# A change to a kernel

A Trainium2 kernel in raw Bass. Each change is traced through the code before it is run; then its result is given, and at the end why.

## The inputs

From the reference program:

~~~python
D_MODEL = 1024
BATCH = 1
SEQ = 256
DEPTH = 2
HEAD_DIM = 64
N_HEADS = D_MODEL // HEAD_DIM
A_HEADS = 4
B_HEADS = 6
C_HEADS = N_HEADS - A_HEADS - B_HEADS
A_WIDTH = A_HEADS * HEAD_DIM
B_WIDTH = B_HEADS * HEAD_DIM
C_WIDTH = C_HEADS * HEAD_DIM
A_QK_DIM = HEAD_DIM // 2
ROPE_THETA = 500000.0
ROPE_FRACTION = 4
DILATED_BRANCHES = ((128, 1), (512, 4), (2048, 16))
DENSE_Q_BLOCK = 128
MOBA_BLOCK = 256
MOBA_TOP_K = 3
MOBA_Q_CHUNK = 16
MEM_LEN = 256
MEM_HEADS = 4
MEM_HEAD_DIM = 64
MEM_WIDTH = MEM_HEADS * MEM_HEAD_DIM
D_FF = 2816
NORM_EPS = 1e-6
NEG_INF = -1e30
POS_OFFSET_MAX = 4096
kernel_name = "hymba_style_diff_dilated_moba_macaron"
_drawn_inputs = setup_inputs
def setup_inputs(seed: int = 0) -> dict:
    key = jax.random.key(seed)
    ks = iter(jax.random.split(key, 40))
    L, D, F = DEPTH, D_MODEL, D_FF
    def nrm(shape, fan_in):
        return jax.random.normal(next(ks), shape, jnp.float32) * fan_in ** -0.5
    def gain(shape):
        return 1.0 + 0.01 * jax.random.normal(next(ks), shape, jnp.float32)
    x = jax.random.normal(next(ks), (BATCH, SEQ, D), jnp.float32)
    mem = jax.random.normal(next(ks), (BATCH, MEM_LEN, D), jnp.float32)
    positions = (jnp.arange(SEQ, dtype=jnp.int32)[None, :]
                 + jax.random.randint(next(ks), (BATCH, 1), 0, POS_OFFSET_MAX, dtype=jnp.int32))
    return {
        "x": x,
        "mem": mem,
        "positions": positions,
        "ffn1_norm": gain((L, D)),
        "ffn1_w_gate": nrm((L, D, F), D),
        "ffn1_w_up": nrm((L, D, F), D),
        "ffn1_w_down": nrm((L, F, D), F),
        "mix_norm": gain((L, D)),
        "w_in": nrm((L, D, 3 * D), D),
        "w_out": nrm((L, D, D), D),
        "diff_lambda_q1": 0.1 * jax.random.normal(next(ks), (L, A_QK_DIM), jnp.float32),
        "diff_lambda_k1": 0.1 * jax.random.normal(next(ks), (L, A_QK_DIM), jnp.float32),
        "diff_lambda_q2": 0.1 * jax.random.normal(next(ks), (L, A_QK_DIM), jnp.float32),
        "diff_lambda_k2": 0.1 * jax.random.normal(next(ks), (L, A_QK_DIM), jnp.float32),
        "diff_subln": gain((L, HEAD_DIM)),
        "memq_norm": gain((L, D)),
        "memkv_norm": gain((L, D)),
        "mem_w_q": nrm((L, D, MEM_WIDTH), D),
        "mem_w_kv": nrm((L, D, 2 * MEM_WIDTH), D),
        "mem_w_o": nrm((L, MEM_WIDTH, D), MEM_WIDTH),
        "ffn2_norm": gain((L, D)),
        "ffn2_w_gate": nrm((L, D, F), D),
        "ffn2_w_up": nrm((L, D, F), D),
        "ffn2_w_down": nrm((L, F, D), F),
        "final_norm": gain((D,)),
    }
def setup_inputs(seed=0):
    import zlib
    import numpy as np
    out = dict(_drawn_inputs(seed))
    spreads = {}
    factors = {'ffn1_norm': 8.0,
     'mix_norm': 5.772,
     'diff_subln': 34.508,
     'memq_norm': 8.0,
     'memkv_norm': 8.0,
     'ffn2_norm': 8.0,
     'final_norm': 32.618}
    for name, (base, spread) in spreads.items():
        noise = np.random.default_rng([zlib.crc32(name.encode()), seed]).standard_normal(out[name].shape)
        drawn = base * np.exp(spread * noise) if base else spread * noise
        out[name] = __import__('jax').numpy.asarray(drawn.astype(out[name].dtype))
    for name, factor in factors.items():
        out[name] = (out[name] * factor).astype(out[name].dtype)
    return out
~~~

## The kernel

This version passes the check below. Parts that the changes do not touch are left out, as marked.

~~~python
import math
from contextlib import ExitStack
import numpy as np
import concourse.bass as bass
from concourse import mybir
F32 = mybir.dt.float32
F32R = mybir.dt.float32r
BF16 = mybir.dt.bfloat16
I32 = mybir.dt.int32
ALU = mybir.AluOpType
ACT = mybir.ActivationFunctionType
AX = mybir.AxisListType
P = 128
D = 1024
SEQ = 256
MEM = 256
DEPTH = 2
FF = 2816
HD = 64
A_HEADS, B_HEADS, C_HEADS = 4, 6, 6
A_MAP = HD // 2
MEM_HEADS = 4
# ... lines 23 to 27 left out
TT = SEQ // P
KC = D // P
PIECE = 1024
RING = 6
RAW = 3
STEPS = FF // 256
HALF = 512
AQ, AK, AV = 0, 256, 512
BQ, BK, BV = 768, 1152, 1536
CQ, CK, CV = 1920, 2304, 2688
BLOCKS = 3 * D // HALF
PLACES = 6
P_FFN = 6 * STEPS
P_MID = 40
P_FFN2 = P_FFN + P_MID
P_LAYER = P_FFN2 + P_FFN
# ... lines 44 to 51 stand in the diff
N_PARAMS = 1 + TT + 4 + 1
N_GAINS = 5
K_CAUSAL, K_DILATED, K_ZERO, K_ID, K_ONE, K_FREQ = 0, 384, 768, 1024, 1152, 1280
K_COLS = K_FREQ + NF
def shape_constants():
    out = np.zeros((P, K_COLS), np.float32)
    for tile, first, keys in ((0, 0, 128), (1, 128, 256)):
        delta = (tile * P + np.arange(P))[:, None] - np.arange(keys)[None, :]
        count = np.zeros(delta.shape)
# ... lines 61 to 63 left out
        out[:, K_DILATED + first:K_DILATED + first + keys] = np.where(
            count > 0, math.sqrt(HD) * np.log(np.maximum(count, 1)), NEG)
    out[:, K_ID:K_ID + P] = np.eye(P)
    out[:, K_ONE:K_ONE + P] = 1.0
    theta = np.float32(ROPE_THETA)
    for at, rot in ((0, ROT), (ROT // 2, ROT_A)):
# ... lines 70 to 93 stand in the diff
        heads = heads_of(group)
        for i in range(len(heads) + 3):
            out = []
            if i < len(heads):
                out.append(("scores", heads[i]))
            if 0 <= i - 2 < len(heads):
# ... lines 100 to 107 stand in the diff
    def put(*parts):
        for x in parts:
            ev.extend(x if isinstance(x, list) else [x])
    def gain(*chunks):
        return [("mem_gain", kc) for kc in chunks]
    def qk(*pairs):
        return [("turn_qk", p) for p in pairs]
# ... lines 115 to 118 left out
    else:
        put(("in", (1, 1)), ("in", (1, 2)), ("in", (1, 3)), ("in", (2, 0)))
    put(("store_in", 1), ("rotate", "a"), gain(0, 1), ("in", (2, 1)), gain(2, 3), ("in", (2, 2)), qk(0, 1),
        gain(4, 5), ("in", (2, 3)), next(a), gain(6, 7), ("in", (3, 0)), ("store_in", 2), next(a))
    for j in range(1, 4):
        put(("in", (3, j)), next(a))
    put(("in", (4, 0)), ("store_in", 3), ("rotate", "b"), next(a), ("in", (4, 1)), next(a), ("in", (4, 2)), qk(2, 3),
        ("in", (4, 3)), next(b), ("in", (5, 0)), ("store_in", 4), qk(4), next(b))
# ... lines 127 to 146 stand in the diff
        heads, part = {}, []
# ... lines 148 to 163 stand in the diff
                count[what] += 1
            part.append((what, arg, n))
        assert piece == layer * P_LAYER + P_FFN2
        layers.append(part)
    return layers, count
def decoder_trunk(nc, t, constants, out):
    layers, count = number_events()
    with ExitStack() as ctx:
        def sb(name, shape, dt=F32):
            return ctx.enter_context(nc.sbuf_tensor(name, shape, dt))
        def sem(name):
            return ctx.enter_context(nc.semaphore(name))
# ... lines 176 to 179 left out
        c_hi = sb("c_hi", [P, KC, SEQ], F32R)
        c_lo = sb("c_lo", [P, KC, SEQ], F32R)
# ... lines 182 to 184 left out
        mem_k = sb("mem_k", [P, 2, MEM])
        mem_q = sb("mem_q", [P, 2, SEQ])
        mem_v = sb("mem_v", [P, TT, MEM_HEADS * HD])
        qkv = sb("qkv", [P, TT, 3 * D])
        qk_cols = sb("qk_cols", [P, 16, SEQ])
        mixed = sb("mixed", [P, TT, D])
        x_in = qkv[:, :, 0:D]
        mem_rows = qkv[:, :, 2 * D:3 * D]
        out_rows = qkv[:, :, 0:D]
        squares = mixed[:, :, :].rearrange("p t (k n) -> p (t k) n", n=SEQ)
# ... lines 195 to 202 stand in the diff
        rot_1 = sb("rot_1", [P, TT, 2 * B_HEADS * ROT])
        rot_2 = sb("rot_2", [P, TT, 2 * B_HEADS * ROT])
        gate = sb("gate", [P, HALF])
# ... lines 206 to 218 left out
        lam = sb("lam", [P, 4, DEPTH, 2])
# ... lines 220 to 224 left out
        sin_h = sb("sin_h", [P, TT, ROT])
        cos_a = sb("cos_a", [P, TT, ROT_A])
        sin_a = sb("sin_a", [P, TT, ROT_A])
# ... lines 228 to 234 stand in the diff
        gains_loaded = sem("gains_loaded")
        x_loaded = [sem(f"x_loaded{i}") for i in range(2)]
        mem_loaded = sem("mem_loaded")
# ... lines 238 to 240 left out
        pieces_used = sem("pieces_used")
# ... lines 242 to 266 left out
        mixed_turned = sem("mixed_turned")
        cols_rounded = sem("cols_rounded")
        cols_split = sem("cols_split")
# ... lines 270 to 275 left out
        rows0_stored = sem("rows0_stored")
        rows1_stored = sem("rows1_stored")
# ... lines 278 to 280 left out
        mem_k_stored = sem("mem_k_stored")
        mem_v_stored = sem("mem_v_stored")
        mem_q_stored = sem("mem_q_stored")
# ... lines 284 to 290 stand in the diff
        mixed_stored = sem("mixed_stored")
        final_loaded = sem("final_loaded")
        out_turned = sem("out_turned")
# ... lines 294 to 297 left out
        def raw(view):
            return view.bitcast(F32)
        def gain_col(layer, which, kc):
            at = (which * DEPTH + layer) * KC + kc
# ... lines 302 to 309 left out
        def last_piece(layer, what, arg):
            return next(n["piece"] for w, a, n in layers[layer] if w == what and a == arg) + 1
        def end_piece(stage):
            layer, which = stage // STAGES, stage % STAGES
            if which == 2:
                return last_piece(layer, "out", KC - 1)
            return layer * P_LAYER + (0, P_FFN, None, P_FFN2)[which]
        def ready_quarter(stage, p):
            if stage == 0:
                return x_turned, p + 1
# ... lines 320 to 325 stand in the diff
            return gain_rows[at:at + DEPTH * KC, :], t[name].rearrange("l (k p) -> (l k) p", p=P)
        owner = {n["map"] + j: n["head"] for part in layers for what, arg, n in part
                 if what == "scores" for j in range(len(arg.maps))}
        place_free = {m: owner[m - PLACES] + 1 for m in owner if m >= PLACES}
        n_heads = count["head"]
        block = ctx.enter_context(nc.Block())
        @block.sync
        def _(sp):
            def load_piece(n, i, source):
                slot = n % RAW
                if n >= RAW:
                    sp.wait_ge(pieces_split, n - RAW + 1 + RING * i)
                sp.dma_start(w_raw[:, slot, :].rearrange("p (k n) -> p k n", n=source.shape[-1]),
                             source).then_inc(weights_loaded[slot], 16)
# ... lines 340 to 391 left out
            sp.wait_ge(applied, n_heads)
# ... lines 393 to 400 left out
        def _(pool):
            count = [0]
            def link(ins):
                count[0] += 1
                ins.then_inc(pool_done, 1)
                pool.wait_ge(pool_done, count[0])
            def load(to, source, signal=params_loaded):
                pool.dma_start(to, source).then_inc(signal, 16)
# ... lines 409 to 418 left out
            def add_squares(stage):
                for p in range(4):
                    pool.wait_ge(x_squared, 4 * stage + p + 1)
                    pool.tensor_tensor(squares[:, 2 * p, :], squares[:, 2 * p, :], squares[:, 2 * p + 1, :],
                                       ALU.add).then_inc(squares_added, 1)
            for layer in range(DEPTH):
                add_squares(STAGES * layer)
                add_squares(STAGES * layer + 1)
                for what, arg, n in layers[layer]:
# ... lines 428 to 431 left out
                    first, heads, wide, rot, cos, sin, blocks = {
# ... lines 433 to 437 left out
                    pool.wait_ge(rows0_stored, layer * BLOCKS + blocks)
                    pool.wait_ge(rows1_stored, layer * BLOCKS + blocks)
# ... lines 440 to 455 left out
        def _(act):
            def prepare(n, i=0, start=False):
                if isinstance(n, int) and not RING <= n < PIECES and not (n < RING and start):
                    return
                slot = n % RING
                act.wait_ge(weights_loaded[n % RAW], 16 * (n // RAW + 1) + 16 * (RING // RAW) * i)
                if n >= RING:
                    act.wait_ge(pieces_used, n - RING + 1 + RING * i)
                act.activation(w_hi[:, slot, :], w_raw[:, n % RAW, :], ACT.Copy).then_inc(pieces_rounded, 1)
# ... lines 465 to 467 left out
            def columns(stage):
                for p in range(4):
                    act.wait_ge(x_updated, 4 * stage + p + 1)
                    if stage < LAST_STAGE:
                        for kc in (2 * p, 2 * p + 1):
                            act.activation(c_hi[:, kc, :], x_cols[:, kc, :], ACT.Copy,
                                           scale=stage_gain(stage, kc)).then_inc(cols_rounded, 1)
# ... lines 475 to 478 left out
            def ffn(f):
# ... lines 480 to 484 left out
                def round_hidden(s, i=0, used=None, to=h_hi):
                    act.wait_ge(hidden_ready, s + 1 + i)
                    if used is not None:
                        act.wait_ge(pieces_used, used + RING * i)
                    act.activation(to[:, :], hidden[:, :], ACT.Copy).then_inc(hidden_rounded, 1)
                ahead(base - 2, 4)
                act.wait_ge(rms_spread, f + 1)
                act.activation(rms_cols[:, :], bank[6][:, 0:SEQ], ACT.Copy).then_inc(rms_cols_ready, 1)
# ... lines 493 to 507 left out
            def middle(layer):
                done = layer * P_LAYER + P_FFN - 2
                for what, arg, n in layers[layer]:
# ... lines 511 to 513 left out
                    if what == "store_in":
                        b = arg
                        act.wait_ge(rms_ready, STAGES * layer + 2)
                        act.wait_ge(pieces_used, last_piece(layer, "in", (b, 3)))
                        act.activation(qkv[:, 0, b * HALF:(b + 1) * HALF], bank[(2 * b) % 4][:, :], ACT.Copy,
                                       scale=rms[:, 3, 0:1]).then_inc(rows0_stored, 1)
                    elif what == "store_k":
                        act.wait_ge(pieces_used, last_piece(layer, "mem_k", 1))
                        act.activation(mem_k[:, :, :], bank[MEM_K][:, :].rearrange("p (k n) -> p k n", k=2),
                                       ACT.Copy).then_inc(mem_k_stored, 1)
                    elif what == "store_q":
                        act.wait_ge(pieces_used, last_piece(layer, "mem_q", 1))
                        act.activation(mem_q[:, :, :], bank[MEM_Q][:, :].rearrange("p (k n) -> p k n", k=2),
                                       ACT.Copy).then_inc(mem_q_stored, 1)
                    elif what == "tables":
# ... lines 529 to 531 left out
                        act.activation(lam[:, 1, :, :], lam[:, 0, :, :], ACT.Exp).then_inc(lambdas_exp, 1)
# ... lines 533 to 538 left out
                    elif what == "turn_mem":
                        act.wait_ge(mem_turned, arg + 1)
                        act.activation(mem_cols[:, 2 * arg:2 * arg + 2, :],
                                       bank[4 + arg % 2][:, :].rearrange("p (k n) -> p k n", k=2),
                                       ACT.Copy).then_inc(mem_cols_ready, 1)
                    elif what == "mem_gain":
                        if arg == 0:
                            act.wait_ge(mem_cols_ready, 4)
                        act.activation(m_hi[:, arg, :], mem_cols[:, arg, :], ACT.Copy,
                                       scale=gain_col(layer, 3, arg)).then_inc(mem_rounded, 1)
                    elif what == "turn_qk":
                        act.wait_ge(qk_turned, n["turn_qk"] + 1)
                        act.activation(qk_cols[:, 2 * arg:2 * arg + 2, :],
# ... lines 552 to 562 stand in the diff
                        for j in range(len(arg.maps)):
                            m = n["map"] + j
                            wide = (128, 256) if arg.group != "m" else (256, 256)
                            act.wait_ge(masked, m + 1)
# ... lines 567 to 575 stand in the diff
                            last.then_inc(exped, 1)
            act.dma_start(const[:, K_ID:K_COLS], constants[:, K_ID:K_COLS]).then_inc(identity_loaded, 16)
            for which in range(2, 5):
                act.dma_start(*gain_load(which)).then_inc(gains_loaded, 16)
            act.wait_ge(gains_turned, 1)
            act.activation(gains[:, :], bank[7][:, 0:10 * KC], ACT.Copy).then_inc(gains_ready, 1)
# ... lines 582 to 596 left out
            for half in range(2):
                at = slice(half * HALF, (half + 1) * HALF)
# ... lines 599 to 601 left out
        def _(dve):
            count = [0]
            def link(ins):
                count[0] += 1
                ins.then_inc(vector_done, 1)
                dve.wait_ge(vector_done, count[0])
            def prepare(n, i=0, start=False):
                if isinstance(n, int) and not RING <= n < PIECES and not (n < RING and start):
                    return
                slot = n % RING
                dve.wait_ge(pieces_rounded, n + 1 + RING * i)
                dve.tensor_tensor(w_lo[:, slot, :], w_raw[:, n % RAW, :], raw(w_hi[:, slot, :]),
                                  ALU.subtract).then_inc(pieces_split, 1)
# ... lines 615 to 633 left out
            def spread(f):
                dve.tensor_scalar(diag[:, 0, :], ident, rms[:, 3, 0:1], None, ALU.mult)
                dve.tensor_scalar(diag[:, 1, :], ident, rms[:, 3, 1:2], None, ALU.mult).then_inc(diag_ready, 1)
            def residual(stage, first=None):
                for p in range(5):
                    if p < 4:
# ... lines 640 to 642 left out
                        if stage:
                            dve.tensor_tensor(x, b, x, ALU.add).then_inc(x_updated, 1)
                        else:
                            dve.tensor_copy(x, b).then_inc(x_updated, 1)
                    if p and first is not None:
# ... lines 648 to 651 left out
                        for k in (2 * q, 2 * q + 1):
                            dve.wait_ge(cols_rounded, first + k + 1)
                            dve.scalar_tensor_tensor(c_lo[:, k, :], x_cols[:, k, :], stage_gain(stage, k),
                                                     raw(c_hi[:, k, :]), ALU.mult,
                                                     ALU.subtract).then_inc(cols_split, 1)
                        if stage == 0 and q < RAW:
                            prepare(q, start=True)
            def ffn(f):
                base = ffn_piece(f)
                s0 = f * STEPS
                def scale_gate(s, used, i=0):
                    dve.wait_ge(pieces_used, used + RING * i)
                    dve.tensor_tensor(gate[:, :].rearrange("p (c n) -> p c n", c=2),
                                      bank[GATE][:, :].rearrange("p (c n) -> p c n", c=2),
                                      rms_cols[:, :].unsqueeze(1).broadcast_to([P, 2, SEQ]),
                                      ALU.mult).then_inc(gates_scaled, 1)
                def multiply(s, used, i=0):
                    dve.wait_ge(gates_active, s + 1 + i)
                    dve.scalar_tensor_tensor(gate[:, :].rearrange("p (c n) -> p c n", c=2),
                                             gate[:, :].rearrange("p (c n) -> p c n", c=2), 0.5,
                                             rms_cols[:, :].unsqueeze(1).broadcast_to([P, 2, SEQ]),
                                             ALU.mult, ALU.mult).then_inc(gates_weighted, 1)
                    dve.wait_ge(pieces_used, used + RING * i)
                    dve.wait_ge(gates_weighted, s + 1 + i)
                    dve.tensor_tensor(hidden[:, :], bank[UP][:, :], gate[:, :], ALU.mult).then_inc(hidden_ready, 1)
                def split_hidden(s, i=0, hi=h_hi, lo=h_lo):
                    dve.wait_ge(hidden_rounded, s + 1 + i)
                    dve.tensor_tensor(lo[:, :], hidden[:, :], raw(hi[:, :]),
                                      ALU.subtract).then_inc(hidden_split, 1)
# ... lines 681 to 698 left out
                scale_gate(s0 + STEPS - 1, n + 2)
                ahead(n, 3)
                multiply(s0 + STEPS - 1, n + 4)
# ... lines 702 to 708 stand in the diff
                link(dve.tensor_reduce(rms_a[:, 0, :], sq_a[:, :, :, :].rearrange("p t h d -> p (t h) d"),
                                       AX.X, ALU.add))
                rsqrt(rms_a[:, 3, :], rms_a[:, 0, :], rms_a[:, 0, :], rms_a[:, 2, :], HD, None)
                flat = out_a[:, :, :, :].rearrange("p t h d -> p (t h) d")
                factor = rms_a[:, 3, :].unsqueeze(2).broadcast_to([P, TT * A_HEADS, HD])
                link(dve.tensor_tensor(flat, flat, factor, ALU.mult))
                g = subln[:, layer, :].unsqueeze(1).broadcast_to([P, A_HEADS, HD])
                for tt in range(TT):
                    last = dve.tensor_tensor(mixed[:, tt, 0:A_HEADS * HD].rearrange("p (h d) -> p h d", d=HD),
                                             out_a[:, tt, :, :], g, ALU.mult)
                last.then_inc(mixed_stored, 1)
            def middle(layer):
                done = layer * P_LAYER + P_FFN - 2
                for what, arg, n in layers[layer]:
# ... lines 723 to 725 left out
                    if what == "store_in":
                        b = arg
                        dve.wait_ge(pieces_used, last_piece(layer, "in", (b, 3)))
                        dve.tensor_scalar(qkv[:, 1, b * HALF:(b + 1) * HALF], bank[(2 * b + 1) % 4][:, :],
                                          rms[:, 3, 1:2], None, ALU.mult).then_inc(rows1_stored, 1)
                    elif what == "store_v":
                        dve.wait_ge(pieces_used, last_piece(layer, "mem_v", 1))
                        dve.tensor_copy(mem_v[:, :, :], bank[MEM_V][:, :].rearrange("p (k n) -> p k n", k=2))\
                           .then_inc(mem_v_stored, 1)
# ... lines 735 to 745 left out
                    elif what == "mem_gain":
                        dve.wait_ge(mem_rounded, layer * KC + arg + 1)
                        dve.scalar_tensor_tensor(m_lo[:, arg, :], mem_cols[:, arg, :], gain_col(layer, 3, arg),
                                                 raw(m_hi[:, arg, :]), ALU.mult, ALU.subtract).then_inc(mem_split, 1)
                    elif what == "norm":
                        norm(STAGES * layer + arg)
                        if arg == 2:
                            link(dve.tensor_scalar(rms_scaled[:, :], rms[:, 3, :], -HD ** -0.5, None, ALU.mult))
# ... lines 754 to 765 stand in the diff
                            dve.wait_ge(scored, m + 1)
                            if m >= PLACES:
                                dve.wait_ge(probs_turned, place_free[m])
                            wide = (128, 256) if arg.group != "m" else (256, 256)
                            at = 0
                            for tt in range(TT):
                                if arg.group == "m":
                                    mask, scale = const[:, K_ZERO:K_ZERO + 256], rms_scaled[:, tt:tt + 1]
                                else:
                                    mask = const[:, arg.mask + at:arg.mask + at + wide[tt]]
# ... lines 776 to 781 left out
                    elif what == "turn":
                        h = n["head"]
                        dve.wait_ge(probs_turned, h + 1)
                        if h >= 2:
# ... lines 786 to 819 stand in the diff
                freq = const[:, K_FREQ:K_FREQ + NF]
                for tt in range(TT):
                    for part in range(2):
                        last = dve.tensor_scalar(angle[:, 0, part, tt, :], freq, pos_f[:, tt:tt + 1], None, ALU.mult)
# ... lines 824 to 879 left out
            for half in range(2):
                dve.wait_ge(out_turned, half + 1)
                at = slice(half * HALF, (half + 1) * HALF)
# ... lines 883 to 888 left out
            for half in range(2):
                at = slice(half * HALF, (half + 1) * HALF)
                dve.tensor_scalar(out_rows[:, 1, at], out_rows[:, 1, at], rms[:, 3, 1:2], None,
                                  ALU.mult).then_inc(out1_ready, 1)
        @block.tensor
        def _(pe):
            reader = {}
            def claim(b):
                if b in reader:
                    pe.wait_ge(*reader[b])
# ... lines 899 to 907 left out
            def signal(ins, c, closing):
                if c == KC - 1:
                    ins.then_inc(pieces_used, 1)
# ... lines 911 to 924 left out
            def ffn(f, cols_at):
                base = ffn_piece(f)
                s0 = f * STEPS
                def columns(n, b, i=0, wait_cols=False, halves=(0, 1)):
                    for half in halves:
                        slot = (n + half) % RING
                        pe.wait_ge(pieces_split, n + half + 1 + RING * i)
                        for k in range(4):
                            kc = 4 * half + k
                            if wait_cols:
                                pe.wait_ge(cols_split, cols_at + kc + 1)
                            for fc in range(2):
                                at = k * 256 + fc * P
# ... lines 938 to 940 left out
                        last.then_inc(pieces_used, 1)
                def down(n, s, first, final, i=0, hi=h_hi, lo=h_lo):
# ... lines 943 to 946 left out
                    for half in range(2):
                        slot = (n + half) % RING
                        pe.wait_ge(pieces_split, n + half + 1 + RING * i)
                        for c in range(KC):
                            at = c % 2 * SEQ
# ... lines 952 to 983 left out
            def half_product(n, half, b, lhs, rhs, ready):
# ... lines 985 to 991 left out
                last.then_inc(pieces_used, 1)
            def full_product(n, kc, first, final):
                pe.wait_ge(pieces_split, n + 1)
                for c in range(KC):
                    if first and c % 2 == 0:
                        claim(c // 2)
                    at = c % 2 * SEQ
# ... lines 999 to 1001 left out
            def middle(layer):
                c0 = layer * T_LAYER
                for what, arg, n in layers[layer]:
                    if what == "in":
# ... lines 1006 to 1008 left out
                        for k in range(2):
                            if b == 0:
                                pe.wait_ge(cols_split, c0 + T_MIX + 2 * j + k + 1)
# ... lines 1012 to 1017 left out
                        last.then_inc(pieces_used, 1)
# ... lines 1019 to 1023 left out
                    elif what == "turn_mem":
# ... lines 1025 to 1027 left out
                        for k in range(2):
                            for tt in range(TT):
                                at = k * 256 + tt * P
# ... lines 1031 to 1034 left out
                    elif what == "mem_k":
                        slot = n["piece"] % RING
                        if arg == 0:
                            claim(MEM_K)
                        half_product(n["piece"], arg, MEM_K, lambda k, kc, j: w(slot, k * 256 + j * P, k * 256 + (j + 1) * P),
                                     lambda k, kc, j: (m_hi[:, kc, :], m_lo[:, kc, :]),
                                     lambda kc: (mem_split, layer * KC + kc + 1))
                        reader[MEM_K] = (mem_k_stored, layer + 1)
# ... lines 1043 to 1054 stand in the diff
                            claim(MEM_Q)
                        half_product(n["piece"], arg, MEM_Q, lambda k, kc, j: w(slot, k * 256 + j * P, k * 256 + (j + 1) * P),
                                     lambda k, kc, j: col(kc, 0, SEQ),
# ... lines 1058 to 1081 stand in the diff
                        claim(b)
                        for k in range(2):
                            blk = 2 * arg + k
                            first = blk * P if blk < 4 else (BQ + (blk - 4) * P if blk < 10 else CQ + (blk - 10) * P)
                            for tt in range(TT):
                                at = k * 256 + tt * P
# ... lines 1088 to 1090 left out
                    elif what == "scores":
# ... lines 1092 to 1095 left out
                        elif not mem:
                            pe.wait_ge(qk_stored, layer * 8 + max(kb for _, kb, _, _ in arg.maps) // 2 + 1)
                        for j, (qb, kb, p0, ps) in enumerate(arg.maps):
# ... lines 1099 to 1101 left out
                            at = 0
                            for tt in range(TT):
                                keys = 256 if mem else (tt + 1) * P
                                q, k = (mem_q, mem_k) if mem else (qk_cols, qk_cols)
                                last = pe.matmul(bank[b][:, at:at + keys], q[p0:p0 + ps, qb, tt * P:(tt + 1) * P],
                                                 k[p0:p0 + ps, kb, 0:keys], start=True, stop=True)
                                at += keys
                            last.then_inc(scored, 1)
# ... lines 1110 to 1149 stand in the diff
                    pe.wait_ge(gains_loaded, 16 * N_GAINS)
                    pe.transpose(bank[7][:, 0:10 * KC], gain_rows[:, :], const[0:10 * KC, K_ID:K_ID + 10 * KC])\
                      .then_inc(gains_turned, 1)
                    reader[7] = (gains_ready, 1)
                pe.wait_ge(x_loaded[p // 2], 16)
                for k in range(2):
                    for tt in range(TT):
                        at = k * 256 + tt * P
# ... lines 1158 to 1184 left out
def kernel(**inputs):
# ... lines 1186 to 1189 left out
    def add(name, a):
# ... lines 1191 to 1199 left out
~~~

## The check

Each version is built for the chip and then run in the instruction-level simulator with its race detector on. The run must end, and the outputs must be finite and agree with the reference within bounds. A version can fail by a data race, a semaphore race, a deadlock, NaN or inf, wrong values, a read of memory that it has not written, or a refusal by the build. The simulator fills memory that was never written with NaN and refuses most reads of bytes that still belong to an earlier tile.

## Change 1, to the kernel above

~~~diff
--- before.py
+++ after.py
@@ -44,8 +44,6 @@
 PIECES = DEPTH * P_LAYER
 STAGES = 4
 LAST_STAGE = STAGES * DEPTH
-MIXED_PAIRS = 5
-BATCHES = 6
 T_FFN1, T_MIX, T_OUT, T_MQ, T_MO, T_FFN2, T_LAYER = 0, 8, 16, 24, 32, 34, 42
 ROT, ROT_A = HD // 4, A_MAP // 4
 NF = ROT // 2 + ROT_A // 2
@@ -70,24 +68,24 @@
         out[:, K_FREQ + at:K_FREQ + at + rot // 2] = theta ** (-np.arange(0, rot, 2, dtype=np.float32) / np.float32(rot))
     return out
 class Head:
-    def __init__(self, group, h, maps, v_col, mask, batch, slot, last):
+    def __init__(self, group, h, maps, v_col, mask, chunk):
         self.group, self.h, self.maps, self.v_col, self.mask = group, h, maps, v_col, mask
-        self.batch, self.slot, self.last = batch, slot, last
+        self.chunk = chunk
 def heads_of(group):
     out = []
     if group == "a":
         for h in range(A_HEADS):
             maps = [((2 * h + j) // 4, 2 + (2 * h + j) // 4, 32 * ((2 * h + j) % 4), 32) for j in (0, 1)]
-            out.append(Head(group, h, maps, AV + h * HD, K_CAUSAL, 4, h, h == 3))
+            out.append(Head(group, h, maps, AV + h * HD, K_CAUSAL, h // 2))
     elif group in "bc":
         q0, k0, v0 = (4, 7, BV) if group == "b" else (10, 13, CV)
         mask = K_DILATED if group == "b" else K_CAUSAL
         for h in range(B_HEADS):
             out.append(Head(group, h, [(q0 + h // 2, k0 + h // 2, 64 * (h % 2), 64)],
-                            v0 + h * HD, mask, 3, h % 3, h % 3 == 2))
+                            v0 + h * HD, mask, (2 if group == "b" else 5) + h // 2))
     else:
         for h in range(MEM_HEADS):
-            out.append(Head(group, h, [(h // 2, h // 2, 64 * (h % 2), 64)], h * HD, K_ZERO, 4, h, h == 3))
+            out.append(Head(group, h, [(h // 2, h // 2, 64 * (h % 2), 64)], h * HD, K_ZERO, KC - 2 + h // 2))
     return out
 def middle_events(layer):
     def steps(group):
@@ -100,8 +98,10 @@
                 out.append(("turn", heads[i - 2]))
             if 0 <= i - 3 < len(heads):
                 out.append(("apply", heads[i - 3]))
-            if group == "a" and 0 <= i - 1 < len(heads):
-                out.append(("combine", heads[i - 1]))
+            if 0 <= i - 1 < len(heads):
+                out.append(("normalise", heads[i - 1]))
+            if group != "a" and 0 <= i - 3 < len(heads) and (i - 3) % 2:
+                out.append(("chunk", heads[i - 3]))
             yield out
     a, b, c, m = (steps(g) for g in "abcm")
     ev = []
@@ -127,20 +127,20 @@
     for j in range(1, 4):
         put(("in", (5, j)), next(b))
     put(("mem_k", 0), ("store_in", 5), ("rotate", "c"), next(b), ("turn_mixed", 0), ("mem_k", 1), next(b), ("out", 0),
-        ("store_k", 0), next(b), ("out", 1), qk(5, 6), next(b), ("turn_mixed", 1), next(c), ("out", 2), qk(7),
-        next(c), ("out", 3), next(c), next(c), next(c), next(c), ("turn_mixed", 2), next(c), ("out", 4), next(c),
-        ("out", 5), next(c), ("turn_mixed", 3), ("out", 6), ("out", 7))
+        ("store_k", 0), next(b), ("out", 1), qk(5, 6), next(b), ("out", 2), next(c), qk(7), ("out", 3), next(c),
+        next(c), next(c), ("out", 4), next(c), next(c), ("out", 5), next(c), next(c), next(c), ("out", 6),
+        ("out", 7))
     put(("residual", 2), ("mem_v", 0), ("mem_q", 0), ("norm", 2), ("mem_q", 1), ("store_q", 0), next(m),
         ("mem_v", 1), next(m), ("store_v", 0))
     for x in m:
         put(x)
-    put(("turn_mixed", 4), ("mem_o", 0), ("mem_o", 1))
+    put(("mem_o", 0), ("mem_o", 1))
     assert not list(a) + list(b) + list(c)
     return ev
 PIECE_EVENTS = ("in", "out", "mem_k", "mem_v", "mem_q", "mem_o")
-CLOSING = (("out", KC - 1), ("mem_o", 1))
+CLOSING = (("out", KC - 1), ("mem_o", 1), ("mem_q", 1))
 def number_events():
-    count = {"head": 0, "map": 0, "batch": 0, "turn_qk": 0, "turn_mixed": 0}
+    count = {"head": 0, "map": 0, "turn_qk": 0}
     layers = []
     for layer in range(DEPTH):
         piece = layer * P_LAYER + P_FFN
@@ -148,16 +148,15 @@
         events = middle_events(layer)
         for what, arg in events:
             if what == "scores":
-                heads[arg.group, arg.h] = {k: count[k] for k in ("head", "map", "batch")}
+                heads[arg.group, arg.h] = {k: count[k] for k in ("head", "map")}
                 count["head"] += 1
                 count["map"] += len(arg.maps)
-                count["batch"] += arg.last
         for what, arg in events:
             n = {}
             if what in PIECE_EVENTS:
                 n = {"piece": piece}
                 piece += 1
-            elif what in ("scores", "turn", "apply", "combine"):
+            elif what in ("scores", "turn", "apply", "normalise", "chunk"):
                 n = heads[arg.group, arg.h]
             elif what in count:
                 n = {what: count[what]}
@@ -195,8 +194,8 @@
         probs = sb("probs", [P, PLACES, HALF])
         probs_t = sb("probs_t", [P, 2, HALF])
         bias = sb("bias", [P, PLACES, TT])
-        sums = sb("sums", [P, 2, TT, 4, 2])
-        recips = sb("recips", [P, 2, TT, 4, 2])
+        sums = sb("sums", [P, PLACES, TT])
+        recips = sb("recips", [P, PLACES, TT])
         out_a = sb("out_a", [P, TT, A_HEADS, HD])
         sq_a = sb("sq_a", [P, TT, A_HEADS, HD])
         rms_a = sb("rms_a", [P, 4, TT * A_HEADS])
@@ -228,7 +227,7 @@
         ident = const[:, K_ID:K_ID + P]
         bank = [ctx.enter_context(nc.psum_tensor(f"bank{i}", [P, HALF], F32)) for i in range(8)]
         GATE, UP = 4, 5
-        MEM_K, MEM_V, MEM_Q = 1, 7, 0
+        MEM_K, MEM_V, MEM_Q, TURN_A = 1, 7, 0, 4
         OUT_BANKS = ((4, 5), (7, 0))
         params_loaded = sem("params_loaded")
         identity_loaded = sem("identity_loaded")
@@ -284,7 +283,7 @@
         scored = sem("scored")
         masked = sem("masked")
         exped = sem("exped")
-        combined = sem("combined")
+        normalised = sem("normalised")
         probs_turned = sem("probs_turned")
         probs_stored = sem("probs_stored")
         applied = sem("applied")
@@ -320,6 +319,10 @@
             if p < 3:
                 return quarter_done, 3 * (stage - 1) + p + 1
             return pieces_used, end_piece(stage)
+        result = bank[7][:, 0:SEQ]
+        def chunk_split(layer, arg):
+            first = T_MO - (KC - 2) if arg.group == "m" else T_OUT
+            return layer * T_LAYER + first + arg.chunk + 1
         def gain_load(which):
             name = ("ffn1_norm", "mix_norm", "memq_norm", "memkv_norm", "ffn2_norm")[which]
             at = which * DEPTH * KC
@@ -552,11 +555,13 @@
                                        bank[4 + n["turn_qk"] % 2][:, :].rearrange("p (k n) -> p k n", k=2),
                                        ACT.Copy).then_inc(qk_stored, 1)
                     elif what == "turn_mixed":
-                        act.wait_ge(mixed_turned, n["turn_mixed"] + 1)
-                        p = min(arg, 3)
-                        act.activation(c_hi[:, 2 * p:2 * p + 2, :],
-                                       bank[4 + n["turn_mixed"] % 2][:, :].rearrange("p (k n) -> p k n", k=2),
+                        act.wait_ge(mixed_turned, layer + 1)
+                        act.activation(c_hi[:, 0:2, :], bank[TURN_A][:, :].rearrange("p (k n) -> p k n", k=2),
                                        ACT.Copy).then_inc(cols_rounded, 2)
+                    elif what == "chunk":
+                        act.wait_ge(pieces_used, last_piece(layer, *(("mem_q", 1) if arg.group == "m" else ("in", (5, 3)))))
+                        act.wait_ge(applied, n["head"] + 1)
+                        act.activation(c_hi[:, arg.chunk, :], result, ACT.Copy).then_inc(cols_rounded, 1)
                     elif what == "residual":
                         columns(STAGES * layer + arg)
                     elif what == "scores":
@@ -567,9 +572,7 @@
                             at = 0
                             for tt in range(TT):
                                 view = probs[:, m % PLACES, at:at + wide[tt]]
-                                total = sums[:, n["batch"] % 2, tt, arg.slot, j:j + 1]
-                                if tt == 0 and j == 0 and arg.slot == 0 and n["batch"] >= 2:
-                                    act.wait_ge(mixed_stored, n["batch"] - 1)
+                                total = sums[:, m % PLACES, tt:tt + 1]
                                 last = act.activation(view, view, ACT.Exp, scale=-1.0,
                                                       bias=bias[:, m % PLACES, tt:tt + 1], accum_out=total)
                                 at += wide[tt]
@@ -702,7 +705,7 @@
                 ahead(n + 3, 1)
                 split_hidden(s0 + STEPS - 1, hi=last_hi, lo=last_lo)
                 ahead(n + 4, 2)
-            def finish_a(layer, n):
+            def finish_a(layer):
                 b = bank[7][:, :].rearrange("p (t h d) -> p t h d", t=TT, h=A_HEADS)
                 link(dve.tensor_copy(out_a[:, :, :, :], b))
                 link(dve.tensor_tensor(sq_a[:, :, :, :], out_a[:, :, :, :], out_a[:, :, :, :], ALU.mult))
@@ -754,12 +757,14 @@
                     elif what == "residual":
                         residual(STAGES * layer + arg, layer * T_LAYER + T_MQ)
                     elif what == "turn_mixed":
-                        first = layer * T_LAYER + (T_MO if arg == 4 else T_OUT + 2 * arg)
-                        dve.wait_ge(cols_rounded, first + 2)
-                        p = min(arg, 3)
-                        b = bank[4 + n["turn_mixed"] % 2][:, :].rearrange("p (k n) -> p k n", k=2)
-                        dve.tensor_tensor(c_lo[:, 2 * p:2 * p + 2, :], b, raw(c_hi[:, 2 * p:2 * p + 2, :]),
+                        dve.wait_ge(cols_rounded, layer * T_LAYER + T_OUT + 2)
+                        b = bank[TURN_A][:, :].rearrange("p (k n) -> p k n", k=2)
+                        dve.tensor_tensor(c_lo[:, 0:2, :], b, raw(c_hi[:, 0:2, :]),
                                           ALU.subtract).then_inc(cols_split, 2)
+                    elif what == "chunk":
+                        dve.wait_ge(cols_rounded, chunk_split(layer, arg))
+                        dve.tensor_tensor(c_lo[:, arg.chunk, :], result, raw(c_hi[:, arg.chunk, :]),
+                                          ALU.subtract).then_inc(cols_split, 1)
                     elif what == "scores":
                         for j in range(len(arg.maps)):
                             m = n["map"] + j
@@ -786,34 +791,31 @@
                             dve.wait_ge(applied, h - 1)
                         wide = 384 if arg.group != "m" else 512
                         dve.tensor_copy(probs_t[:, h % 2, 0:wide], bank[6][:, 0:wide]).then_inc(probs_stored, 1)
-                    elif what == "combine":
-                        combine(arg, n, layer)
-                    elif what == "apply" and arg.last:
+                    elif what == "normalise" and arg.group == "a":
+                        combine(n, layer)
+                    elif what == "normalise":
+                        normalise(arg, n)
+                    elif what == "apply" and arg.group == "a" and arg.h == A_HEADS - 1:
                         dve.wait_ge(applied, n["head"] + 1)
-                        if arg.group == "a":
-                            finish_a(layer, n)
-                            continue
-                        nh, half = arg.batch, n["batch"] % 2
-                        dve.wait_ge(exped, n["map"] + 1)
-                        link(dve.reciprocal(recips[:, half, :, 0:nh, 0], sums[:, half, :, 0:nh, 0]))
-                        first = {"b": 256, "c": 640, "m": 0}[arg.group] + (arg.h - nh + 1) * HD
-                        for tt in range(TT):
-                            last = dve.tensor_tensor(
-                                mixed[:, tt, first:first + nh * HD].rearrange("p (h d) -> p h d", d=HD),
-                                bank[7][:, tt * nh * HD:(tt + 1) * nh * HD].rearrange("p (h d) -> p h d", d=HD),
-                                recips[:, half, tt, 0:nh, 0].unsqueeze(2).broadcast_to([P, nh, HD]), ALU.mult)
-                        last.then_inc(mixed_stored, 1)
-            def combine(arg, n, layer):
-                m, half, s = n["map"], n["batch"] % 2, arg.slot
-                dve.wait_ge(exped, m + 2)
-                link(dve.reciprocal(recips[:, half, :, s, :], sums[:, half, :, s, :]))
-                link(dve.tensor_scalar(recips[:, half, :, s, 1], recips[:, half, :, s, 1], lam[:, 3, layer, 0:1],
-                                       None, ALU.mult))
-                for tt, (a, b) in enumerate(((0, 128), (128, 384))):
-                    p1, p2 = probs[:, m % PLACES, a:b], probs[:, (m + 1) % PLACES, a:b]
-                    link(dve.tensor_scalar(p2, p2, recips[:, half, tt, s, 1:2], None, ALU.mult))
-                    last = dve.scalar_tensor_tensor(p1, p1, recips[:, half, tt, s, 0:1], p2, ALU.mult, ALU.add)
-                last.then_inc(combined, 1)
+                        finish_a(layer)
+            def combine(n, layer):
+                a = n["map"] % PLACES
+                dve.wait_ge(exped, n["map"] + 2)
+                link(dve.reciprocal(recips[:, a:a + 2, :], sums[:, a:a + 2, :]))
+                link(dve.tensor_scalar(recips[:, a + 1, :], recips[:, a + 1, :], lam[:, 3, layer, 0:1], None, ALU.mult))
+                for tt, at in enumerate((slice(0, 128), slice(128, 384))):
+                    p1, p2 = probs[:, a, at], probs[:, a + 1, at]
+                    link(dve.tensor_scalar(p2, p2, recips[:, a + 1, tt:tt + 1], None, ALU.mult))
+                    last = dve.scalar_tensor_tensor(p1, p1, recips[:, a, tt:tt + 1], p2, ALU.mult, ALU.add)
+                last.then_inc(normalised, 1)
+            def normalise(arg, n):
+                a = n["map"] % PLACES
+                dve.wait_ge(exped, n["map"] + 1)
+                link(dve.reciprocal(recips[:, a, :], sums[:, a, :]))
+                split = 256 if arg.group == "m" else 128
+                for tt, at in enumerate((slice(0, split), slice(split, split + 256))):
+                    last = dve.tensor_scalar(probs[:, a, at], probs[:, a, at], recips[:, a, tt:tt + 1], None, ALU.mult)
+                last.then_inc(normalised, 1)
             def angles():
                 dve.wait_ge(params_loaded, 16 * N_PARAMS)
                 link(dve.tensor_copy(pos_f[:, :], pos[:, :]))
@@ -1043,12 +1045,12 @@
                     elif what == "mem_v":
                         slot = n["piece"] % RING
                         if arg == 0:
-                            claim(MEM_V)
+                            claim(7)
                         half_product(n["piece"], arg, MEM_V,
                                      lambda k, kc, j: (m_hi[:, kc, j * P:(j + 1) * P], m_lo[:, kc, j * P:(j + 1) * P]),
                                      lambda k, kc, j: w(slot, k * 256, (k + 1) * 256),
                                      lambda kc: (mem_split, layer * KC + kc + 1))
-                        reader[MEM_V] = (mem_v_stored, layer + 1)
+                        reader[7] = (mem_v_stored, layer + 1)
                     elif what == "mem_q":
                         slot = n["piece"] % RING
                         if arg == 0:
@@ -1058,24 +1060,22 @@
                                      lambda kc: (cols_split, c0 + T_MQ + kc + 1))
                         reader[MEM_Q] = (mem_q_stored, layer + 1)
                     elif what == "out":
-                        pe.wait_ge(cols_split, c0 + T_OUT + arg // 2 * 2 + 2)
+                        pe.wait_ge(cols_split, c0 + T_OUT + max(arg, 1) + 1)
                         full_product(n["piece"], arg, arg == 0, arg == KC - 1)
                     elif what == "mem_o":
-                        pe.wait_ge(cols_split, c0 + T_MO + 2)
+                        pe.wait_ge(cols_split, c0 + T_MO + arg + 1)
                         full_product(n["piece"], KC - 2 + arg, arg == 0, arg == 1)
                     elif what == "residual":
                         updates(STAGES * layer + arg)
                     elif what == "turn_mixed":
-                        b = 4 + n["turn_mixed"] % 2
-                        pe.wait_ge(mixed_stored, layer * BATCHES + (1, 3, 4, 5, 6)[arg])
-                        claim(b)
+                        pe.wait_ge(mixed_stored, layer + 1)
+                        claim(TURN_A)
                         for k in range(2):
-                            first = (2 * (arg % 4) + k) * P
                             for tt in range(TT):
                                 at = k * 256 + tt * P
-                                last = pe.transpose(bank[b][:, at:at + P], mixed[:, tt, first:first + P], ident)
+                                last = pe.transpose(bank[TURN_A][:, at:at + P], mixed[:, tt, k * P:(k + 1) * P], ident)
                         last.then_inc(mixed_turned, 1)
-                        reader[b] = (cols_split, c0 + (T_MO if arg == 4 else T_OUT + 2 * arg) + 2)
+                        reader[TURN_A] = (cols_split, c0 + T_OUT + 2)
                     elif what == "turn_qk":
                         pe.wait_ge(rotated, layer * 3 + {0: 1, 1: 1, 2: 2, 3: 2, 4: 2}.get(arg, 3))
                         b = 4 + n["turn_qk"] % 2
@@ -1110,40 +1110,49 @@
                             reader[b] = (masked, m + 1)
                     elif what == "turn":
                         h, m = n["head"], n["map"]
-                        if arg.group == "a":
-                            pe.wait_ge(combined, layer * A_HEADS + arg.h + 1)
-                        else:
-                            pe.wait_ge(exped, m + 1)
+                        pe.wait_ge(normalised, h + 1)
                         claim(6)
                         for k in range(4 if arg.group == "m" else 3):
-                            last = pe.transpose(bank[6][:, k * P:(k + 1) * P], probs[:, m % PLACES, k * P:(k + 1) * P], ident)
+                            to = k // 2 + 2 * (k % 2) if arg.group == "m" else k
+                            last = pe.transpose(bank[6][:, to * P:(to + 1) * P],
+                                                probs[:, m % PLACES, k * P:(k + 1) * P], ident)
                         last.then_inc(probs_turned, 1)
                         reader[6] = (probs_stored, h + 1)
                     elif what == "apply":
                         h = n["head"]
                         pe.wait_ge(probs_stored, h + 1)
-                        if arg.slot == 0:
-                            claim(7)
-                            if arg.group == "m":
-                                pe.wait_ge(mem_v_stored, layer + 1)
-                            else:
-                                stored = layer * BLOCKS + {"a": 2, "b": 4, "c": 6}[arg.group]
-                                pe.wait_ge(rows0_stored, stored)
-                                pe.wait_ge(rows1_stored, stored)
-                        for tt in range(TT):
-                            at = (tt * arg.batch + arg.slot) * HD
-                            if arg.group == "m":
-                                terms = [(2 * tt, 0), (2 * tt + 1, 1)]
-                            else:
+                        if arg.group == "m":
+                            pe.wait_ge(mem_v_stored, layer + 1)
+                        elif arg.h == 0:
+                            stored = layer * BLOCKS + {"a": 2, "b": 4, "c": 6}[arg.group]
+                            pe.wait_ge(rows0_stored, stored)
+                            pe.wait_ge(rows1_stored, stored)
+                        if arg.group == "a":
+                            if arg.h == 0:
+                                claim(7)
+                            for tt in range(TT):
+                                at = (tt * A_HEADS + arg.h) * HD
                                 terms = [(0, 0)] if tt == 0 else [(1, 0), (2, 1)]
-                            for k, (blk, vt) in enumerate(terms):
-                                v = mem_v if arg.group == "m" else qkv
-                                last = pe.matmul(bank[7][:, at:at + HD], probs_t[:, h % 2, blk * P:(blk + 1) * P],
-                                                 v[:, vt, arg.v_col:arg.v_col + HD],
-                                                 start=k == 0, stop=k == len(terms) - 1)
-                        last.then_inc(applied, 1)
-                        if arg.last:
-                            reader[7] = (mixed_stored, n["batch"] + 1)
+                                for k, (blk, vt) in enumerate(terms):
+                                    last = pe.matmul(bank[7][:, at:at + HD], probs_t[:, h % 2, blk * P:(blk + 1) * P],
+                                                     qkv[:, vt, arg.v_col:arg.v_col + HD],
+                                                     start=k == 0, stop=k == len(terms) - 1)
+                            last.then_inc(applied, 1)
+                            if arg.h == A_HEADS - 1:
+                                reader[7] = (mixed_stored, layer + 1)
+                        else:
+                            if arg.h % 2 == 0:
+                                claim(7)
+                            p0 = HD * (arg.h % 2)
+                            to = result[p0:p0 + HD, :]
+                            v = mem_v if arg.group == "m" else qkv
+                            pe.matmul(to, v[:, 0, arg.v_col:arg.v_col + HD], probs_t[:, h % 2, 0:SEQ],
+                                      start=True, stop=False, skip_group_check=True)
+                            late = 0 if arg.group == "m" else P
+                            pe.matmul(to[:, late:SEQ], v[:, 1, arg.v_col:arg.v_col + HD],
+                                      probs_t[:, h % 2, SEQ:2 * SEQ - late],
+                                      start=False, stop=True, skip_group_check=True).then_inc(applied, 1)
+                            reader[7] = (cols_split, chunk_split(layer, arg))
             pe.wait_ge(identity_loaded, 16)
             for p in range(4):
                 if p == 2:
~~~

### Trace

1. The hunks, in order.
 - Constants: MIXED_PAIRS and BATCHES go.
 - `Head`: `chunk` replaces `batch`, `slot` and `last`. Chunks are a: h//2, b: 2 to 4, c: 5 to 7, m: 6 and 7.
 - `steps`: `combine` becomes `normalise` for all groups. `chunk` is added for odd heads of b, c and m.
 - Event list: one `turn_mixed` is left (b's tail), and `out` events move. `CLOSING` gains ("mem_q", 1).
 - `number_events`: batch counts go.
 - `sums` and `recips`: now [P, 6, 2], indexed by `m % PLACES`.
 - PSUM: TURN_A = bank 4, and `result` = bank 7 columns 0:256. `chunk_split` gives a threshold on `cols_rounded` and `cols_split`.
 - ACT: `turn_mixed` covers chunks 0 and 1, `chunk` rounds bank 7 into `c_hi`, and the wait on `mixed_stored` before `sums` goes.
 - DVE: `chunk` writes `c_lo`, and `combine`/`normalise` increment `normalised`. The batch evacuation goes.
 - PE: new `out`/`mem_o` thresholds, a permuted transpose for m, and an `apply` writing [64, 256] results to bank 7 partitions 0:64 or 64:128.

2. Event numbering. Does each generator run out exactly? a yields 4+3 = 7 steps: two `next(a)` in the printed put with `rotate a`, three in the loop, two beside `("in", (4, 1))`, making 7. b yields 9: two in the put with `("in", (4, 3))`, three in `put(("in", (5, j)), next(b))`, four in the new put. c yields 9: 1 + 1 + 2 + 2 + 3. The assert on leftovers holds, and heads are numbered a, b, c, m in score order.

3. `sums` and `recips` slots. Maps per layer are 8 + 6 + 6 + 4 = 24. Group a starts at m = 0, 2, 4, 6, slots 0, 2, 4, 0, so `sums[:, a:a + 2, :]` never runs past slot 5; layer 1 starts at 24, slot 0 again. Can ACT overwrite slot m%6 at m+6 before the reciprocal has read it? ACT waits for `masked` of m+6, which DVE issues after the `link(dve.reciprocal(...))` for m, and `link` waits for completion. That replaces the removed `mixed_stored` wait.

4. `normalise` values. Ordinary maps are 128 + 256 wide, and the slices are 0:128 and 128:384; for m they are 0:256 and 256:512. DVE waits for `exped` at map+1, or map+2 in `combine`, and the reciprocal is linked before its use as a per-partition scalar. PE's `turn` waits for `normalised` at h+1, and heads are normalised in head order, so the count matches.

5. Layout of `probs_t`. Ordinary blocks are (key 0, query 0), (key 0, query 1), (key 1, query 1). The first matmul takes columns 0:256 with v tile 0; the second takes 256:384 into queries 128:256, with late = 128. For m, `to = k // 2 + 2 * (k % 2)` sends k = 0, 1, 2, 3 to 0, 2, 1, 3, giving key 0 in 0:256 and key 1 in 256:512. Both products are v.T @ probs, for m each of shape [64, 256]; the arithmetic is right.

6. Accumulation bits in bank 7. An even head starts on quadrants 0 and 1, an odd head on quadrants 2 and 3. The Trainium skill's PSUM page says a `first_mm` matmul clears only the quadrants it writes, within that bank. The even head's data survives, and the second matmul with `start=False` adds where the bits are set.

7. When are `c_hi` chunks overwritten? ACT's `chunk` for b waits for `pieces_used` of ("in", (5, 3)), so the projection's reads have ended. For m it waits for ("mem_q", 1). Both ACT and DVE write after PE's last use of the old columns.

8. Where does the first `chunk` event stand in the list? In `steps`, step i carries `chunk` for heads[i - 3] when `(i - 3) % 2` is nonzero; the first is i = 4, head b1, chunk 2. b's steps: i = 0 and 1 beside `("in", (4, 3))` and `qk(4)`; i = 2, 3, 4 with `("in", (5, 1))`, `(5, 2)`, `(5, 3)`. So chunk 2 is emitted right after in (5, 3). The next put reads `("mem_k", 0), ("store_in", 5), ("rotate", "c"), next(b), ("turn_mixed", 0)`. The chunk for b1 and the whole of step i = 5 therefore precede `turn_mixed`.

9. Do the counters allow that order? Before this region, layer 0 has `cols_rounded` = 16: eight columns each from stages 0 and 1, as T_OUT = 16 states. ACT's chunk for b1 waits for `applied`, rounds, and increments by 1, giving 17. DVE's chunk does `dve.wait_ge(cols_rounded, chunk_split(layer, arg))`, with chunk_split = 0 + 16 + 2 + 1 = 19. The missing 2 can come from ACT's `turn_mixed` (`then_inc(cols_rounded, 2)`), or from further chunks.

10. Can ACT reach `turn_mixed` while DVE waits at 17 of 19? ACT goes on to step i = 5, whose first event is `scores` of b5, map 8 + 5 = 13. It does `act.wait_ge(masked, m + 1)`, that is 14. DVE masks map 13 in the `scores` event of step 5, which stands after chunk b1 in DVE's list, and DVE is still inside chunk b1. ACT waits for DVE's mask 13, and DVE waits for ACT's `turn_mixed`. ACT's next chunk (b3, step i = 6) is later still. This is a cycle.

11. Could another increment lift `cols_rounded`? The printed incrementers are `columns` (called at residual events), `turn_mixed` and `chunk`, all on ACT in list order. The next residual, `("residual", 2)`, stands after all `out` events. Lines 511-513 and 723-725 on ACT and DVE are left out; they stand ahead of the event branches and cannot move `turn_mixed` ahead of step 5, since every engine walks `layers[layer]` in one order.

12. PE has the same trouble independently. At step i = 5, `apply` of b2 has `arg.h % 2 == 0` and claims bank 7, whose reader is `(cols_split, 19)` from b0/b1. `cols_split` stands at 16 and can get at most 1 from chunk 2 before `turn_mixed`, whose transposes PE issues after that claim. PE would block there even if DVE got past its wait.

13. Remaining places. The thresholds otherwise end right: chunk 7 at T_OUT + 8 = 24, m chunks at 33 and 34, `out` arg 1 at 18. They presume that chunks 0 and 1 are counted first, which the list contradicts. `claim(7)` for `mem_v` equals `claim(MEM_V)`. The later `mem_o` waits are consistent.

14. Weighing. Values, slots and bank use close. The order of chunk b1 against `turn_mixed` makes DVE wait for 19 with only 17 available, while ACT needs DVE's mask 13 to supply the rest. This follows from program order on the queues and holds on every schedule, already in layer 0. No race or wrong value is found ahead of it. The forecast is a deadlock.

Verdict before the run: it deadlocks (chance of passing: 3 in 100).

### Result

The version deadlocked.

~~~text
DeadlockException: Deadlock detected!
simulate(): machine quiescent with 32 timeline(s) still parked — deadlock:
  core 0 I-181: parked on SemWait { wait: SyncWait { sync_type: semaphore, id: 110, ant_name: Some("pieces_split"), wait_mode: sem_ge_imm, wait_value: Some(96), wait_reg: None }, receive_overhead_ns: 0 }
  core 0 I-2257: parked on SemWait { wait: SyncWait { sync_type: semaphore, id: 138, ant_name: Some("cols_rounded"), wait_mode: sem_ge_imm, wait_value: Some(19), wait_reg: None }, receive_overhead_ns: 7 }
  core 0 I-4592: parked on SemWait { wait: SyncWait { sync_type: semaphore, id: 139, ant_name: Some("cols_split"), wait_mode: sem_ge_imm, wait_value: Some(19), wait_reg: None }, receive_overhead_ns: 29 }
  core 0 I-541: parked on SemWait { wait: SyncWait { sync_type: semaphore, id: 147, ant_name: Some("rows1_stored"), wait_mode: sem_ge_imm, wait_value: Some(6), wait_reg: None }, receive_overhead_ns: 35 }
[cut]
~~~

## Trying a fix

Steps 8 to 12 found this: the message shows DVE's `cols_rounded` wait at 19, PE's `cols_split` claim at 19, and Pool on `rows1_stored` 6; the list is cut. One repair is to count chunks 0 and 1 before chunk 2, so `turn_mixed` moves between `("in", (5, 3))` and b's fifth step.

~~~diff
--- before.py
+++ after.py
@@ -125,7 +125,8 @@
     put(("in", (4, 0)), ("store_in", 3), ("rotate", "b"), next(a), ("in", (4, 1)), next(a), ("in", (4, 2)), qk(2, 3),
         ("in", (4, 3)), next(b), ("in", (5, 0)), ("store_in", 4), qk(4), next(b))
-    for j in range(1, 4):
+    for j in range(1, 3):
         put(("in", (5, j)), next(b))
-    put(("mem_k", 0), ("store_in", 5), ("rotate", "c"), next(b), ("turn_mixed", 0), ("mem_k", 1), next(b), ("out", 0),
+    put(("in", (5, 3)), ("turn_mixed", 0), next(b))
+    put(("mem_k", 0), ("store_in", 5), ("rotate", "c"), next(b), ("mem_k", 1), next(b), ("out", 0),
         ("store_k", 0), next(b), ("out", 1), qk(5, 6), next(b), ("out", 2), next(c), qk(7), ("out", 3), next(c),
         next(c), next(c), ("out", 4), next(c), next(c), ("out", 5), next(c), next(c), next(c), ("out", 6),
~~~

`turn_mixed` lifts both column counts to 18 before chunk b1 makes them 19. Group a has ended by then, so `mixed_stored` is available, and PE's transposes follow its last read of the mix columns. Bank 4 is claimed earlier than before, but its readers are earlier events. Piece numbers stay the same. The left-out lookahead around `CLOSING` and the never-reached m group remain the main risks. Chance of passing: 80 in 100.

The patched version passed the check.

The run confirms that the patch cures the fault: group m was reached and both layers ran to the end. The patched version was not run on a chip. The patch adds no wait and gives up no part of the change; PE's transposes of chunks 0 and 1 merely stand ahead of `("mem_k", 0)` and b's last steps. The message names no engines, so the try's DVE, PE and Pool are readings from the printed waits. No other printed place needs mending.

## Why change 1 failed

Each engine walks `layers[layer]` in one order, so a wait cannot be met by an increment that its engine reaches only after that same wait has been passed; the rule comes from the code. Before the change, `turn_mixed` events alone made these increments between the residuals, in ascending chunk order, so thresholds and list agreed. A chip would hang too, on the same unsatisfiable waits (not run).

The trace in hindsight. The forecast was right. Step 9 decided it, after step 8 had placed chunk b1 ahead of `turn_mixed`, and step 10 closed the cycle. The message gives the two thresholds; the counts of 16 and 17 are worked from the code.

Step 11 rests partly on left-out lines: the printed call of ACT's `columns` stands at the residual event, yet the roundings of stages 0 and 1 that step 9 counts must be made in lines not shown. What lines 511-513 and 723-725 do is not shown either; the printed lines around them show only that they stand ahead of the branches. Step 10's wait for `masked` 14 follows from the code, and the message as printed does not confirm where ACT stands.

The second block, step 12's bank 7 claim, is gone from the patched version as well, since the one moved event supplies both counts. Step 13's finding that the remaining thresholds end right agrees with the pass.

To carry over. When thresholds on a shared counting semaphore are computed from chunk numbers, list the increments in each engine's event order and check that every increment that a wait counts can be reached without that wait being passed first. Emitting the lower-numbered chunks ahead of the wait is one way to ensure this; an increment later in the list is also fine where its engine can get there without the waiting engine.
